# A change to a kernel

A Trainium2 kernel in Tile for eight cores. Each change is traced through the code before it is run; then its result is given, and at the end why.

## The inputs

From the reference program:

~~~python
D_MODEL = 1024
BATCH = 1
SEQ = 512
DEPTH = 2
DEC_BATCH = 1
DEC_SEQ = 256
PAST_LEN = 128
N_META = 16
BLOCK = 128
WINDOW = 128
N_HEADS = 8
N_KV_HEADS = 2
GQA_GROUP = N_HEADS // N_KV_HEADS
HEAD_DIM = 64
Q_DIM = N_HEADS * HEAD_DIM
KV_DIM = N_KV_HEADS * HEAD_DIM
POOL_DIM = D_MODEL // 2
POOL_WINDOWS = (2, 4, 8, 16)
N_POOL_GROUPS = len(POOL_WINDOWS)
POOL_GROUP = POOL_DIM // N_POOL_GROUPS
IN_DIM = Q_DIM + 2 * KV_DIM + POOL_DIM
MIX_DIM = Q_DIM + POOL_DIM
N_FOURIER_GROUPS = 4
FOURIER_GROUP = D_MODEL // N_FOURIER_GROUPS
D_FF = 2816
N_EVEN = (DEPTH + 1) // 2
N_ODD = DEPTH // 2
EPS = 1e-6
NEG_INF = -1e30
kernel_name = "hybrid_bidir_swa_pool_fnet_encoder"
_drawn_inputs = setup_float32
def setup_float32(seed: int = 0) -> dict:
    key = jax.random.key(0)
    ks = jax.random.split(key, 20)
    f32 = jnp.float32
    def nrm(k, shape, scale):
        return jax.random.normal(k, shape, f32) * scale
    def gain(k, shape):
        return 1.0 + 0.02 * jax.random.normal(k, shape, f32)
    return {
        "x_prompt": nrm(ks[0], (BATCH, SEQ, D_MODEL), 1.0),
        "x_sample": nrm(ks[1], (DEC_BATCH, DEC_SEQ, D_MODEL), 1.0),
        "meta_tokens": nrm(ks[2], (N_META, D_MODEL), 1.0),
        "norm_ffn1": gain(ks[3], (DEPTH, D_MODEL)),
        "ffn1_w_gate": nrm(ks[4], (DEPTH, D_MODEL, D_FF), D_MODEL ** -0.5),
        "ffn1_w_up": nrm(ks[5], (DEPTH, D_MODEL, D_FF), D_MODEL ** -0.5),
        "ffn1_w_down": nrm(ks[6], (DEPTH, D_FF, D_MODEL), D_FF ** -0.5),
        "norm_mix": gain(ks[7], (DEPTH, D_MODEL)),
        "w_in_ap": nrm(ks[8], (N_EVEN, D_MODEL, IN_DIM), D_MODEL ** -0.5),
        "attn_sink": nrm(ks[9], (N_EVEN, N_HEADS), 0.5),
        "pool_w": nrm(ks[10], (N_EVEN, N_POOL_GROUPS, POOL_GROUP, POOL_GROUP), POOL_GROUP ** -0.5),
        "pool_scale": gain(ks[11], (N_EVEN, POOL_DIM)),
        "w_out_ap": nrm(ks[12], (N_EVEN, MIX_DIM, D_MODEL), MIX_DIM ** -0.5),
        "w_out_fourier": nrm(ks[13], (N_ODD, D_MODEL, D_MODEL), D_MODEL ** -0.5),
        "norm_ffn2": gain(ks[14], (DEPTH, D_MODEL)),
        "ffn2_w_gate": nrm(ks[15], (DEPTH, D_MODEL, D_FF), D_MODEL ** -0.5),
        "ffn2_w_up": nrm(ks[16], (DEPTH, D_MODEL, D_FF), D_MODEL ** -0.5),
        "ffn2_w_down": nrm(ks[17], (DEPTH, D_FF, D_MODEL), D_FF ** -0.5),
        "norm_final": gain(ks[18], (D_MODEL,)),
    }
def setup_float32(seed=0):
    import zlib
    import numpy as np
    out = dict(_drawn_inputs(seed))
    spreads = {}
    factors = {'norm_ffn1': 5.222,
     'norm_mix': 3.657,
     'attn_sink': 60.352,
     'pool_scale': 5.024,
     'norm_ffn2': 6.078,
     'norm_final': 8.391}
    for name, (base, spread) in spreads.items():
        noise = np.random.default_rng([zlib.crc32(name.encode()), seed]).standard_normal(out[name].shape)
        drawn = base * np.exp(spread * noise) if base else spread * noise
        out[name] = __import__('jax').numpy.asarray(drawn.astype(out[name].dtype))
    for name, factor in factors.items():
        out[name] = (out[name] * factor).astype(out[name].dtype)
    return out
def setup_inputs():
    return {k: jnp.asarray(v).astype(jnp.bfloat16) for k, v in setup_float32(0).items()}
~~~

## The kernel

This version passes the check below. Parts that the changes do not touch are left out, as marked.

~~~python
import math
import ml_dtypes
import numpy as np
import concourse.bass as bass
import concourse.tile as tile
from concourse import mybir
BF = mybir.dt.bfloat16
F32 = mybir.dt.float32
I32 = mybir.dt.int32
AF = mybir.ActivationFunctionType
ALU = mybir.AluOpType
ALL = ("core_a", "core_b", "hbm")
GROUPS = [list(range(8))]
EPS = 1e-6
D = 1024
FF = 352
MT = [(0, 128), (128, 128), (256, 96)]
CH = [
    dict(name="P1", seq=0, pos=0, T=256, tiles=[(0, 128), (128, 128)]),
    dict(name="P2", seq=0, pos=256, T=272, tiles=[(0, 128), (128, 128), (256, 16)]),
    dict(name="S", seq=1, pos=0, T=272, tiles=[(0, 128), (128, 128), (256, 16)]),
]
SEQS = [528, 272]
SEQ_TILES = [[(128 * i, min(128, L - 128 * i)) for i in range((L + 127) // 128)] for L in SEQS]
# ... lines 25 to 40 left out
def _bf(a):
    return np.ascontiguousarray(np.asarray(a, dtype=np.float64).astype(np.float32).astype(ml_dtypes.bfloat16))
def _dft(n, rows, cols, scale, fn):
    k = (np.outer(rows, cols) % n).astype(np.float64)
    return fn(2 * np.pi * k / n) * scale
def _consts():
# ... lines 47 to 52 left out
    c["slopes"] = np.ascontiguousarray(np.tile((2.0 ** -(np.arange(8) + 1.0))[:, None, None], (1, 128, 1)).astype(np.float32))
# ... lines 54 to 72 left out
    pb = np.zeros((8, 128, nt, 144))
    for r in range(8):
        w = (2, 4, 8, 16)[r // 2]
        j = 0
        for s, L in enumerate(SEQS):
            B = np.zeros((L, L))
# ... lines 79 to 90 left out
def kernel(tc, ins, outs):
    nc = tc.nc
    cst = {k: nc.inline_tensor(v, name="kc_" + k) for k, v in _consts().items()}
    pools = []
    def pool(name, bufs, psum=False):
        cm = tc.psum_pool(name=name, bufs=bufs) if psum else tc.sbuf_pool(name=name, bufs=bufs)
        pools.append(cm)
        return cm.__enter__()
    P = pool("persist", 1)
    X = pool("xload", 3)
    W = pool("work", 3)
    W2 = pool("work2", 2)
    PG = pool("pg", 2, True)
    PD = pool("pd", 3, True)
    PM = pool("pm", 1, True)
    def dma(out, in_, eng=None):
        return (eng or nc.sync).dma_start(out=out, in_=in_)
    def load(name, shape, dt, src, eng=None, tag=None):
        t = P.tile(shape, dt, name=name, tag=tag, bufs=3) if tag else P.tile(shape, dt, name=name)
        dma(t[:], src, eng)
        return t
    def x_rows(ch, off, n):
        src = ins["x_sample"]
        a = ch["pos"] + off
        parts = []
        if a < 16:
            parts.append((0, 16 - a, ins["meta_tokens"][a:16, :]))
            parts.append((16 - a, n - (16 - a), src[0, 0 : a + n - 16, :]))
        else:
            parts.append((0, n, src[0, a - 16 : a - 16 + n, :]))
        return parts
    xt = {}
    def load_x(ci):
        for ti, (o, n) in enumerate(CH[ci]["tiles"]):
            t = X.tile([128, D], BF, name="xt", tag="xt", bufs=6)
            for p0, pn, src in x_rows(CH[ci], o, n):
                dma(t[p0 : p0 + pn, :], src)
            xt[ci, ti] = t
    wg, wu, wd = {}, {}, {}
    def load_w(f, l, which):
        k = (f, l)
        if which == "g":
            wg[k] = load("wg%d%d" % k, [128, 8, FF], BF, ins["ffn%d_w_gate" % f][l].rearrange("(k p) f -> p k f", p=128), tag="wg")
        elif which == "u":
            wu[k] = load("wu%d%d" % k, [128, 8, FF], BF, ins["ffn%d_w_up" % f][l].rearrange("(k p) f -> p k f", p=128), tag="wu")
        else:
            t = P.tile([128, 3, D], BF, name="wd%d%d" % k, tag="wd", bufs=3)
            src = ins["ffn%d_w_down" % f][l]
            dma(t[:, 0:2, :], src[0:256, :].rearrange("(k p) f -> p k f", p=128))
            dma(t[0:96, 2, :], src[256:352, :])
            wd[k] = t
    ident = P.tile([128, 128], BF, name="ident")
    grow = P.tile([8, 128], BF, name="grow")
    growb = P.tile([9, 128], BF, name="growb")
    gcol = P.tile([128, 17], F32, name="gcol")
    grow1 = P.tile([1, 128], BF, name="grow1")
    gcol1 = P.tile([128, 1], F32, name="gcol1")
    tiny = P.tile([1, 2], F32, name="tiny")
# ... lines 149 to 156 left out
    xs = [P.tile([128, 3, 128], BF, name="xs%d" % i) for i in range(2)]
    gcol0 = P.tile([128, 9], F32, name="gcol0")
# ... lines 159 to 171 left out
    zeros = P.tile([128, 512], BF, name="zeros")
    nc.vector.memset(zeros[:], 0.0)
    ones = P.tile([128, 1], BF, name="ones")
    nc.vector.memset(ones[:], 1.0)
    hb = [P.tile([128, 8, c["T"] + 4], BF, name="hb" + c["name"]) for c in CH]
    own = [P.tile([128, c["T"] + 4], BF, name="own" + c["name"]) for c in CH]
    send = [P.tile([128, 8, c["T"]], BF, name="send" + c["name"]) for c in CH]
    recv = [P.tile([128, 8, c["T"]], BF, name="recv" + c["name"]) for c in CH]
    h = [P.tile([128, c["T"]], F32, name="h" + c["name"]) for c in CH]
    rbc = [None] * 3
    rtok = [None] * 3
    bg = []
    owner = []
    vt = [P.tile([128, 3], F32, name="v" + c["name"]) for c in CH]
    def drip(n=1):
        for _ in range(min(n, len(bg))):
            bg.pop(0)()
    def flush():
        drip(len(bg))
        del owner[:]
    def merge(old):
        new = bg[:]
        del bg[:]
        while old or new:
            if old:
                bg.append(old.pop(0))
            if new:
                bg.append(new.pop(0))
    def rsqrt_steps(v, outs_):
        d = {}
        def t(k, dt=F32):
            d[k] = W2.tile([128, 3], dt, name="n" + k, tag="n" + k)
            return d[k]
        def f1():
            nc.vector.tensor_single_scalar(t("s", I32)[:], v[:].bitcast(I32), 1, op=ALU.logical_shift_right)
        def f2():
            nc.vector.tensor_scalar(t("y")[:].bitcast(I32), d["s"][:], -1.0, float(0x5F3759DF), op0=ALU.mult, op1=ALU.add)
        def f3():
            nc.vector.tensor_tensor(t("a")[:], d["y"][:], d["y"][:], op=ALU.mult)
        def f4():
            nc.vector.tensor_tensor(t("b")[:], d["a"][:], v[:], op=ALU.mult)
        def f5():
            nc.vector.tensor_scalar(t("c")[:], d["b"][:], 0.375, -1.25, op0=ALU.mult, op1=ALU.add)
        def f6():
            nc.vector.tensor_tensor(t("d")[:], d["c"][:], d["b"][:], op=ALU.mult)
        def f7():
            for o in outs_:
                nc.vector.scalar_tensor_tensor(o[:], in0=d["d"][:], scalar=1.875, in1=d["y"][:], op0=ALU.add, op1=ALU.mult)
        return [f1, f2, f3, f4, f5, f6, f7]
    def finish_stats(ci):
        owner.append(ci)
        r = W.tile([128, 3], F32, name="rt", tag="rt%d" % ci, bufs=2)
        rh = W.tile([128, 3], BF, name="rh", tag="rh%d" % ci, bufs=2)
        rtok[ci] = (r, rh)
        bg.extend(rsqrt_steps(vt[ci], [rh, r]))
    def seed_stats(ci, src):
        bg.append(lambda: nc.vector.tensor_scalar(vt[ci][:], src[:], 1.0 / D, EPS, op0=ALU.mult, op1=ALU.add))
    def prep_gains():
        ps = PM.tile([128, 16], F32, name="psg0", tag="pm")
        nc.tensor.matmul(ps[:, :8], grow[:], ident[:8, :8], start=True, stop=True)
        nc.vector.tensor_copy(gcol0[:, :8], ps[:, :8])
    def prep_gain0():
        ps = PG.tile([128, 512], F32, name="psg2", tag="g")
        nc.tensor.matmul(ps[:, 0:1], grow[:], ident[:8, bass.ds(pid_p, 1)], start=True, stop=True)
        nc.vector.tensor_copy(gcol0[:, 8:9], ps[:, 0:1])
    def prep_gains2():
        ps = PM.tile([128, 16], BF, name="psg1", tag="pm")
        nc.tensor.transpose(ps[:, :9], growb[:], ident[:9, :9])
        nc.vector.tensor_copy(gcol[:, 8:17], ps[:, :9])
    sst = [P.tile([128, 3], F32, name="ss" + c["name"]) for c in CH]
    for t in sst:
        nc.vector.memset(t[:], 0.0)
    def pro_square(ci, ti):
        n = CH[ci]["tiles"][ti][1]
        x = xt[ci, ti]
        junk = W2.tile([128, D], BF, name="junk", tag="junk")
        if ti == 0:
            nc.vector.tensor_tensor_reduce(junk[:n, :], x[:n, :], x[:n, :], 1.0, 0.0, ALU.mult, ALU.add, sst[ci][:n, ti : ti + 1])
        else:
            nc.scalar.activation(junk[:n, :], x[:n, :], AF.Square, accum_out=sst[ci][:n, ti : ti + 1])
    def pro_stats(ci):
        seed_stats(ci, sst[ci])
        finish_stats(ci)
    def pro_transpose(ci, ti):
        o, n = CH[ci]["tiles"][ti]
        x = xt[ci, ti]
        ps = PD.tile([128, 8, 128], BF, name="pst", tag="pd")
        ps2 = PG.tile([128, 8, 128], BF, name="pst2", tag="u") if ti == 1 else ps
        for k in range(8):
            nc.tensor.transpose((ps if k < 4 else ps2)[:, k, :n], x[:n, 128 * k : 128 * k + 128], ident[:n, :n])
        return ps, ps2
    def pro_evac(ci, ti, ps, k0=0, k1=8):
        o, n = CH[ci]["tiles"][ti]
        if k0 > 0 or k1 == 8:
            nc.vector.tensor_tensor(hb[ci][:, k0:k1, o : o + n], ps[:, k0:k1, :n], gcol0[:, k0:k1].unsqueeze(2).broadcast_to([128, k1 - k0, n]), op=ALU.mult)
            drip()
        else:
            for k in range(k0, k1):
                nc.scalar.activation(hb[ci][:, k, o : o + n], ps[:, k, :n], AF.Copy, scale=gcol0[:, k : k + 1])
    def pro_all(ci):
        nt = len(CH[ci]["tiles"])
        pss = [pro_transpose(ci, t) for t in range(nt)]
        pro_evac(ci, 1, pss[1][0], 0, 4)
        pro_evac(ci, 0, pss[0][0])
        if nt == 3:
            pro_evac(ci, 2, pss[2][0])
        pro_evac(ci, 1, pss[1][1], 4, 8)
    def pro_resid(ci):
        ch = CH[ci]
        ps2 = PM.tile([128, 512], BF, name="pst2", tag="pm") if ci == 2 else PD.tile([128, 512], BF, name="pst2", tag="pd")
        for ti, (o, n) in enumerate(ch["tiles"]):
            src = xt[ci, ti][:n, bass.ds(pid_p * 128, 128)] if ci == 2 else xs[ci][:n, ti, :]
            nc.tensor.transpose(ps2[:, o : o + n], src, ident[:n, :n])
        nc.scalar.copy(h[ci][:], ps2[:, : ch["T"]])
    def exchange_rs(ci):
        with tc.collective(replica_groups=GROUPS, shared_outs=[recv[ci][:]], sems=1, stream="c%d" % ci) as cc:
            inc = cc.remote_dma_broadcast_einops(recv[ci][:], send[ci][:], remote_sem=cc.sems[0], rearrange="R p S f -> S p R f")
            cc.wait_inc(cc.sems[0], inc, acquire=[recv[ci][:]])
    def exchange_ag(ci):
        with tc.collective(replica_groups=GROUPS, shared_outs=[hb[ci][:]], sems=1, stream="c%d" % ci) as cc:
            inc = cc.remote_dma_broadcast_einops(hb[ci][:], own[ci][:], remote_sem=cc.sems[0], repeat="R p f -> S p R f")
            cc.wait_inc(cc.sems[0], inc, acquire=[hb[ci][:]])
    relieve = [False]
    def publish1(ci, gain):
        T = CH[ci]["T"]
        sq = W.tile([128, 272], BF, name="sq", tag="sq")
        nc.scalar.activation(sq[:, :T], h[ci][:], AF.Square)
        if relieve[0]:
            nc.scalar.activation(own[ci][:, :T], h[ci][:], AF.Copy, scale=gain)
        else:
            nc.vector.tensor_scalar(own[ci][:, :T], h[ci][:], gain, None, op0=ALU.mult)
        return sq
    def token_sums(tl, sq, dst):
        ps = PM.tile([128, 4], F32, name="pss", tag="pm")
        nt = len(tl)
        n0 = tl[0][1]
        full = sum(1 for _, n in tl if n == n0)
        for i, (o, n) in enumerate(tl):
            nc.tensor.matmul(ps[:n, i : i + 1], sq[:, o : o + n], ones[:], start=True, stop=True)
        cp = nc.vector.tensor_copy
        cp(dst[:n0, 0:full], ps[:n0, :full])
        if full < nt:
            n = tl[-1][1]
            cp(dst[:n, full:nt], ps[:n, full:nt])
    def publish2(ci, sq, mirrored=False):
        T = CH[ci]["T"]
        if mirrored:
            tl = CH[ci]["tiles"]
            nt = len(tl)
            ps = PM.tile([128, 512], F32, name="pmir", tag="pm") if ci == 2 else PD.tile([128, 512], F32, name="pmir", tag="pd")
# ... lines 322 to 330 left out
            token_sums(CH[ci]["tiles"], sq, own[ci][:, T : T + 4])
        exchange_ag(ci)
    def norm_stats(ci, mix=False):
        T = CH[ci]["T"]
        old = []
        if mix:
            old = bg[:]
            del bg[:]
        else:
            flush()
        sv = W.tile([128, 3], F32, name="nsv", tag="nsv%d" % ci, bufs=2)
        bg.append(lambda: nc.vector.tensor_reduce(sv[:], hb[ci][:, :, T : T + 3].rearrange("p r t -> p t r"), axis=mybir.AxisListType.X, op=ALU.add))
        seed_stats(ci, sv)
        finish_stats(ci)
        merge(old)
    def norm_bc(ci):
        ch = CH[ci]
        if ci in owner:
            flush()
        rh = rtok[ci][1]
        pb = PM.tile([128, 512], F32, name="prb", tag="pm")
        for i, (o, n) in enumerate(ch["tiles"]):
            nc.tensor.matmul(pb[:, o : o + n], rh[:n, i : i + 1].broadcast_to([n, 128]), ident[:n, :n], start=True, stop=True)
        b = W.tile([128, 272], F32, name="rb", tag="rb%d" % ci, bufs=1)
        nc.scalar.copy(b[:, : ch["T"]], pb[:, : ch["T"]])
        rbc[ci] = b
    scl = [0.5] * 3
    def ffn(ci, f, l, tags={}, late=False, gfirst=False, hooks={}, dve_evac=(2, 5), tanh=False):
        scl[ci] = 0.25 if tanh else 0.5
        T = CH[ci]["T"]
        key = (f, l)
        act = W2.tile([128, 3, 272], BF, name="act", tag="act")
        pgs, pus, pds, tg = {}, {}, {}, {}
        def hook(n):
            for fn in hooks.get(n, ()):
                fn()
        def gate(mi):
            m0, mn = MT[mi]
            pgs[mi] = pg = PG.tile([128, 512], F32, name="psg", tag="g")
            for k in range(8):
                if mi == 2 and k == 7:
                    hook("h2")
                nc.tensor.matmul(pg[:mn, :T], wg[key][:, k, m0 : m0 + mn], hb[ci][:, k, :T], start=k == 0, stop=k == 7)
        def up(mi):
            m0, mn = MT[mi]
            pus[mi] = pu = PG.tile([128, 512], F32, name="psu", tag="u")
            for k in range(8):
                nc.tensor.matmul(pu[:mn, :T], wu[key][:, k, m0 : m0 + mn], hb[ci][:, k, :T], start=k == 0, stop=k == 7)
        sg = {}
        def et(mi):
            m0, mn = MT[mi]
            sg[mi] = s = W.tile([128, 272], F32, name="sg", tag="sg")
            t = W.tile([128, 272], F32, name="tg", tag="tg")
            nc.vector.tensor_tensor(t[:mn, :T], pgs[mi][:mn, :T], rbc[ci][:mn, :T], op=ALU.mult)
            drip()
            if tanh:
                tg[mi] = t
                nc.scalar.activation(s[:mn, :T], t[:mn, :T], AF.Tanh, scale=0.5)
            else:
                nc.scalar.activation(s[:mn, :T], t[:mn, :T], AF.Silu)
        def eu(mi):
            m0, mn = MT[mi]
            if tanh:
                u = W.tile([128, 272], F32, name="sg2", tag="sg2")
                nc.vector.scalar_tensor_tensor(u[:mn, :T], in0=sg[mi][:mn, :T], scalar=1.0, in1=tg[mi][:mn, :T], op0=ALU.add, op1=ALU.mult)
                drip()
                sg[mi] = u
            nc.vector.tensor_tensor(act[:mn, mi, :T], pus[mi][:mn, :T], sg[mi][:mn, :T], op=ALU.mult)
            drip()
        def down(m, k0, k1):
            if k0 == 0:
                if m in tags:
                    pds[m] = PG.tile([128, 512], F32, name="psd", tag=tags[m])
                elif m < 3 or m > 4:
                    pds[m] = PD.tile([128, 512], F32, name="psd", tag="pd")
                else:
                    pds[m] = PG.tile([128, 512], F32, name="psd", tag="gu"[m - 3])
            for ki in range(k0, k1):
                kn = MT[ki][1]
                nc.tensor.matmul(pds[m][:, :T], wd[key][:kn, ki, 128 * m : 128 * m + 128], act[:kn, ki, :T], start=ki == 0, stop=ki == 2)
        def evac(m):
            if m in dve_evac:
                nc.vector.tensor_copy(send[ci][:, m, :], pds[m][:, :T])
                drip()
            else:
                nc.scalar.copy(send[ci][:, m, :], pds[m][:, :T])
# ... lines 417 to 463 left out
    def reduce_a(ci):
        T = CH[ci]["T"]
        a = W2.tile([128, 4, 272], BF, name="ra", tag="ra", bufs=1)
        nc.vector.tensor_tensor(a[:, :, :T], recv[ci][:, 0:4, :], recv[ci][:, 4:8, :], op=ALU.add)
        drip()
        b = W2.tile([128, 2, 272], BF, name="rb2", tag="rb2", bufs=1)
        nc.vector.tensor_tensor(b[:, :, :T], a[:, 0:2, :T], a[:, 2:4, :T], op=ALU.add)
        drip()
        half[ci] = b
    def reduce_steps(ci):
        T = CH[ci]["T"]
        st = {}
        def s0():
            st["a"] = a = W2.tile([128, 4, 272], BF, name="ra", tag="ra", bufs=1)
            nc.vector.tensor_tensor(a[:, :, :T], recv[ci][:, 0:4, :], recv[ci][:, 4:8, :], op=ALU.add)
            drip()
        def s1():
            st["b"] = b = W2.tile([128, 2, 272], BF, name="rb2", tag="rb2", bufs=1)
            nc.vector.tensor_tensor(b[:, :, :T], st["a"][:, 0:2, :T], st["a"][:, 2:4, :T], op=ALU.add)
            drip()
        def s2():
            st["c"] = c = W2.tile([128, 272], F32, name="rc", tag="rc", bufs=1)
            nc.vector.tensor_tensor(c[:, :T], st["b"][:, 0, :T], st["b"][:, 1, :T], op=ALU.add)
            drip()
        def s3():
            st["d"] = d = W2.tile([128, 272], F32, name="rd", tag="rd", bufs=1)
            nc.vector.scalar_tensor_tensor(d[:, :T], in0=st["c"][:, :T], scalar=scl[ci], in1=rbc[ci][:, :T], op0=ALU.mult, op1=ALU.mult)
            drip()
        def s4():
            nc.vector.tensor_tensor(h[ci][:], h[ci][:], st["d"][:, :T], op=ALU.add)
            drip()
        return s0, s1, s2, s3, s4
    def reduce_b(ci, kind):
        T = CH[ci]["T"]
        b = half[ci]
        c = W2.tile([128, 272], F32, name="rc", tag="rc", bufs=1)
        nc.vector.tensor_tensor(c[:, :T], b[:, 0, :T], b[:, 1, :T], op=ALU.add)
        drip()
        if kind == "ffn":
            d = W2.tile([128, 272], F32, name="rd", tag="rd", bufs=1)
# ... lines 504 to 510 left out
    w_in = P.tile([128, 8, 256], BF, name="w_in")
    w_o = P.tile([128, 8, 128], BF, name="w_o")
    w_pg = P.tile([128, 4, 128], BF, name="w_pg")
    wpl = P.tile([128, 4, 128], BF, name="wpl")
    wplT = P.tile([128, 4, 128], BF, name="wplT")
    negd = P.tile([128, 384], BF, name="negd")
    bias = P.tile([128, 384], F32, name="abias")
    slp1 = P.tile([128, 1], F32, name="slp1")
    sinkb = P.tile([128, 1], BF, name="sinkb")
    sink = P.tile([128, 1], F32, name="sink")
    poolb = P.tile([128, 8, 144], BF, name="poolb")
    sbufs = [P.tile([128, 385], F32, name="s_%d" % i) for i in range(3)]
    def load_in():
        wi = ins["w_in_ap"][0]
        offs = [pid_s * 64, (pid_s // 4) * 64 + 512, (pid_s // 4) * 64 + 640, pid_s * 64 + 768]
        for q in range(4):
            dma(w_in[:, :, 64 * q : 64 * q + 64], wi[:, bass.ds(offs[q], 64)].rearrange("(k p) f -> p k f", p=128))
    def load_mixer():
        gate_tile(w_o)
        wo = ins["w_out_ap"][0]
        dma(w_o[0:64, :, :], wo[0:512, :].rearrange("(r p) f -> p r f", p=64))
        dma(w_pg[:], wo[512:1024, :].rearrange("(g p) f -> p g f", p=128))
        dma(wpl[:], ins["pool_w"][0].rearrange("g c d -> c g d"))
        dma(negd[:], cst["pdist"][:, :])
        dma(slp1[:], cst["slopes"][bass.ds(pid_s, 1), :, :].rearrange("o p q -> (o p) q"))
        dma(grow1[:], ins["norm_ffn1"][1:2, bass.ds(pid_s * 128, 128)])
        dma(sinkb[:], ins["attn_sink"][0:1, 0:1].broadcast_to([128, 1]))
        dma(poolb[:], cst["poolb"][bass.ds(pid_s, 1), :, :, :].rearrange("o p t q -> (o p) t q"))
    def prep_mixer():
        pt = PG.tile([128, 5, 128], BF, name="wplT", tag="g")
        for g in range(4):
            nc.tensor.transpose(pt[:, g, :], wpl[:, g, :], ident[:])
        nc.tensor.transpose(pt[:, 4, 0:1], grow1[:], ident[:1, :1])
        for g in range(4):
            nc.scalar.activation(wplT[:, g, :], pt[:, g, :], AF.Copy, scale=gcol[:, G_PS + g : G_PS + g + 1])
        nc.scalar.copy(gcol1[:], pt[:, 4, 0:1])
    def prep_mixer1():
        nc.vector.tensor_scalar(bias[:], negd[:], slp1[:], None, op0=ALU.mult)
        nc.vector.tensor_scalar(sink[:], sinkb[:], -1.0, None, op0=ALU.mult)
        for s in sbufs:
            nc.vector.tensor_copy(s[:, 384:385], sink[:])
    def prep_mixer2():
        for hf in range(2):
            pw = PD.tile([128, 4, 128], F32, name="pwc", tag="pd")
            for q in range(4):
                r = 4 * hf + q
                nc.tensor.matmul(pw[64:128, q, :], wplT[:, r // 2, 64 * (r % 2) : 64 * (r % 2) + 64], w_pg[:, r // 2, :], start=True, stop=True)
            nc.scalar.copy(w_o[64:128, 4 * hf : 4 * hf + 4, :], pw[64:128])
    qT = [P.tile([64, L], BF, name="qT%d" % s) for s, L in enumerate(SEQS)]
    kT = [P.tile([64, L], BF, name="kT%d" % s) for s, L in enumerate(SEQS)]
    vu = [[P.tile([128, 128], BF, name="vu%d_%d" % (s, i)) for i in range(len(SEQ_TILES[s]))] for s in range(2)]
    mixT = [P.tile([128, c["T"]], BF, name="mixT" + c["name"]) for c in CH]
    def in_proj(ci):
        ch = CH[ci]
        T, s, pos = ch["T"], ch["seq"], ch["pos"]
        st = {}
        def qk():
            st["pq"] = pq = PD.tile([128, 512], F32, name="pqk", tag="pd")
            for k in range(8):
                nc.tensor.matmul(pq[:, :T], w_in[:, k, 0:128], hb[ci][:, k, :T], start=k == 0, stop=k == 7)
        def v(i, tag="pd"):
            o, n = ch["tiles"][i]
            st["v", i] = pv = (PD if tag == "pd" else PG).tile([128, 512], F32, name="pvu", tag=tag)
            for k in range(8):
                nc.tensor.matmul(pv[:n, :128], hb[ci][:, k, o : o + n], w_in[:, k, 128:256], start=k == 0, stop=k == 7)
        def ve(i):
            o, n = ch["tiles"][i]
            nc.scalar.activation(vu[s][(pos + o) // 128][:n, :], st["v", i][:n, :128], AF.Copy, scale=rtok[ci][0][:n, i : i + 1])
        def qke():
            pq = st["pq"]
            nc.vector.scalar_tensor_tensor(qT[s][:, pos : pos + T], in0=pq[0:64, :T], scalar=-0.125, in1=rbc[ci][0:64, :T], op0=ALU.mult, op1=ALU.mult)
            drip()
            nc.vector.tensor_tensor(kT[s][:, pos : pos + T], pq[64:128, :T], rbc[ci][64:128, :T], op=ALU.mult)
            drip()
        return qk, v, ve, qke
    class Attn:
        def __init__(self, s, i):
            self.s, self.i = s, i
            L = SEQS[s]
            self.q0, self.qn = SEQ_TILES[s][i]
            self.k0, self.k1 = max(0, self.q0 - 128), min(L, self.q0 + 256)
            self.kn = self.k1 - self.k0
            self.lo = 384 - self.kn
            self.kts = [j for j in range(len(SEQ_TILES[s])) if self.k0 <= SEQ_TILES[s][j][0] < self.k1]
        def score_pe(self, tag="pd"):
            s, qn = self.s, self.qn
            self.ps = (PD if tag == "pd" else PG).tile([128, 512], F32, name="pqk2", tag=tag)
            nc.tensor.matmul(self.ps[:qn, : self.kn], qT[s][:, self.q0 : self.q0 + qn], kT[s][:, self.k0 : self.k1], start=True, stop=True)
        def score(self, sb):
            qn, lo = self.qn, self.lo
            c0 = self.k0 - (self.q0 - 128)
            m = W.tile([128, 1], F32, name="am", tag="am")
            nc.vector.tensor_tensor_reduce(sb[:qn, lo:384], self.ps[:qn, : self.kn], bias[:qn, c0 : c0 + self.kn], 1.0, sink[:qn, :], ALU.add, ALU.min, m[:qn, :])
            drip()
            self.pe = W.tile([128, 385], BF, name="ape", tag="ape")
            self.den = W.tile([128, 1], F32, name="aden", tag="aden")
            nc.scalar.activation(self.pe[:qn, lo:385], sb[:qn, lo:385], AF.Exp, bias=m[:qn, :], scale=-1.0, accum_out=self.den[:qn, :])
        def normalize(self):
            qn, lo = self.qn, self.lo
            rec = W.tile([128, 1], F32, name="arec", tag="arec")
            nc.vector.reciprocal(rec[:qn, :], self.den[:qn, :])
            drip()
            self.pn = W.tile([128, 384], BF, name="apn", tag="apn")
            nc.vector.tensor_scalar(self.pn[:qn, lo:384], self.pe[:qn, lo:384], rec[:qn, :], None, op0=ALU.mult)
            drip()
        def flip(self, tag="pm"):
            s, qn = self.s, self.qn
            pt = {"pm": PM, "pd": PD}.get(tag, PG).tile([128, 3, 128], BF, name="apt", tag=tag)
            self.pT = W.tile([128, 3, 128], BF, name="apT", tag="apT")
# ... lines 620 to 624 left out
            if nf:
                nc.scalar.copy(self.pT[:, :nf, :qn], pt[:, :nf, :qn])
            if nf < len(self.kts):
                kk = SEQ_TILES[s][self.kts[-1]][1]
                nc.scalar.copy(self.pT[:kk, nf, :qn], pt[:kk, nf, :qn])
        def mix(self, tag="u"):
            s, i, qn, q0 = self.s, self.i, self.qn, self.q0
            self.po = po = (PD if tag == "pd" else PG).tile([128, 512], F32, name="apo", tag=tag)
# ... lines 633 to 636 left out
            if i + 1 < len(SEQ_TILES[s]):
                srcs.append((i + 1, 0, qn - 8, 8))
            for a, (j, b0, o0, w) in enumerate(srcs):
                kk = SEQ_TILES[s][j][1]
                nc.tensor.matmul(po[64:128, o0 : o0 + w], vu[s][j][:kk, 64:128], poolb[:kk, base + j, b0 : b0 + w], start=a == 0, stop=a == len(srcs) - 1)
            for a, j in enumerate(self.kts):
                kk = SEQ_TILES[s][j][1]
                nc.tensor.matmul(po[0:64, :qn], vu[s][j][:kk, 0:64], self.pT[:kk, a, :qn], start=a == 0, stop=a == len(self.kts) - 1)
        def put(self):
            ci = 2 if self.s else (0 if self.i < 2 else 1)
            q0 = self.q0 - CH[ci]["pos"]
            nc.scalar.copy(mixT[ci][:, q0 : q0 + self.qn], self.po[:, : self.qn])
    def mix_ag(ci):
        with tc.collective(replica_groups=GROUPS, shared_outs=[recv[ci][:]], sems=1, stream="c%d" % ci) as cc:
            inc = cc.remote_dma_broadcast_einops(recv[ci][:], mixT[ci][:], remote_sem=cc.sems[0], repeat="R p f -> S p R f")
            cc.wait_inc(cc.sems[0], inc, acquire=[recv[ci][:]])
    def out_proj(ci, tag="pd"):
        T = CH[ci]["T"]
        pf = (PD if tag == "pd" else PG).tile([128, 512], F32, name="pso", tag=tag)
        for r in range(8):
            nc.tensor.matmul(pf[:, :T], w_o[:, r, :], recv[ci][:, r, :], start=r == 0, stop=r == 7)
        nc.vector.tensor_tensor(h[ci][:], h[ci][:], pf[:, :T], op=ALU.add)
        drip()
    wf = P.tile([128, 8, 128], BF, name="wf")
    dftf = P.tile([128, 544], BF, name="dftf")
    perm = P.tile([128, 128], BF, name="perm")
    wx = P.tile([4, 128], BF, name="wx")
    wx1 = P.tile([1, 4, 128], BF, name="wx1")
    gx = [P.tile([4, c["T"]], BF, name="gx" + c["name"]) for c in CH]
    esum = P.tile([128, 4, 272], BF, name="esum")
    dftl = [P.tile([128, len(SEQ_TILES[s]), 2, L], BF, name="dftl%d" % s) for s, L in enumerate(SEQS)]
    wcs = P.tile([128, 4, 256], BF, name="wcs")
    ftok = [[P.tile([128, 256], BF, name="ft%d_%d" % (s, i)) for i in range(len(SEQ_TILES[s]))] for s in range(2)]
    def gate_tile(t):
        v = t[:].rearrange("p a b -> p (a b)") if len(t.shape) == 3 else t[:].rearrange("p a b c -> p (a b c)")
        nc.vector.memset(v[0:1, 0:1], 0.0)
    def load_wf():
        gate_tile(wf)
        nc.vector.memset(dftf[0:1, 0:1], 0.0)
        nc.vector.memset(perm[0:1, 0:1], 0.0)
        dma(wf[:], ins["w_out_fourier"][0].rearrange("(k p) f -> p k f", p=128))
        dma(dftf[:], cst["dftf"][:, :])
        dma(perm[:], cst["perm"][bass.ds(pid_s, 1), :, :].rearrange("o p q -> (o p) q"))
    def load_dft(s):
        gate_tile(dftl[s])
        dma(dftl[s][:], cst["dftl%d" % s][:, :, :, :])
    def prep_fourier(cs):
        wv = wf[:].rearrange("p (g k) f -> p g k f", k=2)
        dv = dftf[:, 0:512].rearrange("p (c k m) -> p c k m", c=2, k=2)
        pw = PD.tile([128, 4, 128], F32, name="pwf", tag="pd")
        for k in range(2):
            nc.tensor.matmul(pw[:], dv[:, cs, k, :], wv[:, :, k, :], start=k == 0, stop=k == 1)
        nc.scalar.copy(wcs[:, :, 128 * cs : 128 * cs + 128], pw[:])
    def prep_mid():
        wv = wf[:].rearrange("p (g k) f -> p g k f", k=2)
        dv = dftf[:, 512:544].rearrange("p (k g c) -> p k g c", k=2, g=4)
        pw = PD.tile([128, 512], F32, name="pwx", tag="pd")
        for g in range(4):
            for k in range(2):
                nc.tensor.matmul(pw[:4, :128], dv[:, k, g, :], wv[:, g, k, :], start=g == 0 and k == 0, stop=g == 3 and k == 1)
        nc.scalar.copy(wx[:], pw[:4, :128])
        for g in range(4):
            dma(wx1[:, g, :], wx[g : g + 1, :])
    def fold(ci):
        T = CH[ci]["T"]
        hv = hb[ci][:].rearrange("p (g b) t -> p g b t", b=2)
        if ci > 0:
            dma(gx[ci][:], hv[0:1, :, 1, :T])
        nc.vector.tensor_tensor(esum[:, :, :T], hv[:, :, 0, :T], hv[:, :, 1, :T], op=ALU.add)
        drip()
    def fold_odd(ci):
        T = CH[ci]["T"]
        hv = hb[ci][:].rearrange("p (g b) t -> p g b t", b=2)
        nc.vector.tensor_tensor(hv[:, :, 0, :T], hv[:, :, 0, :T], hv[:, :, 1, :T], op=ALU.subtract)
        drip()
    def fourier1(ci):
        ch = CH[ci]
        s, pos = ch["seq"], ch["pos"]
        flush()
        for i, (o, n) in enumerate(ch["tiles"]):
            pf = PG.tile([128, 512], F32, name="pf1", tag="g" if i % 2 else "u")
            for g in range(4):
                nc.tensor.matmul(pf[:n, :128], esum[:, g, o : o + n], wcs[:, g, :128], start=g == 0, stop=False)
            if ci == 0:
                for g in range(4):
                    nc.tensor.matmul(pf[:n, :128], hb[ci][0:1, 2 * g + 1, o : o + n], wx1[:, g, :], start=False, stop=g == 3)
            else:
                nc.tensor.matmul(pf[:n, :128], gx[ci][:, o : o + n], wx[:], start=False, stop=True)
            for g in range(4):
                nc.tensor.matmul(pf[:n, 128:256], hb[ci][:, 2 * g, o : o + n], wcs[:, g, 128:256], start=g == 0, stop=g == 3)
            nc.scalar.activation(ftok[s][(pos + o) // 128][:n, :], pf[:n, :256], AF.Copy, scale=rtok[ci][0][:n, i : i + 1])
    def fourier2(ci):
        part = fourier2_parts(ci, "pd")
        part(range(len(SEQ_TILES[CH[ci]["seq"]])), True)
    def fourier2_parts(ci, tag):
        ch = CH[ci]
        T, s, pos = ch["T"], ch["seq"], ch["pos"]
        st = {"first": True}
        def go(tiles, last):
            tiles = list(tiles)
            if st["first"]:
                st["pf"] = (PM if tag == "pm" else PD).tile([128, 512], F32, name="pf2", tag=tag)
            pf = st["pf"]
            for i in tiles:
                n = SEQ_TILES[s][i][1]
                for cs in range(2):
                    nc.tensor.matmul(pf[:, :T], ftok[s][i][:n, 128 * cs : 128 * cs + 128], dftl[s][:n, i, cs, pos : pos + T], start=st["first"], stop=last and i == tiles[-1] and cs == 1)
                    st["first"] = False
            if last:
                nc.vector.tensor_tensor(h[ci][:], h[ci][:], pf[:, :T], op=ALU.add)
        return go
    fins = [[(16, 128), (144, 112)], [(0, 91), (91, 91), (182, 90)], [(16, 128), (144, 128)]]
    finw = [260, 388, 276]
    fin = [P.tile([128, w], BF, name="fin%d" % i) for i, w in enumerate(finw)]
    finall = [hb[0], P.tile([128, 8, finw[1]], BF, name="fina1"), hb[2]]
    def fin_init():
        for ci in range(3):
            nc.gpsimd.memset(fin[ci][:], 0.0)
    def fin_pub(ci, sq):
        tl = fins[ci]
        nt = len(tl)
        pt = PD.tile([128, 512], BF, name="pft", tag="pd")
        for i, (o, n) in enumerate(tl):
            nc.tensor.transpose(pt[:n, 128 * i : 128 * i + 128], own[ci][:, o : o + n], ident[:])
        n0 = tl[0][1]
        full = sum(1 for _, n in tl if n == n0)
        nc.scalar.copy(fin[ci][:n0, : 128 * full], pt[:n0, : 128 * full])
        if full < nt:
            n = tl[-1][1]
            nc.scalar.copy(fin[ci][:n, 128 * full : 128 * nt], pt[:n, 128 * full : 128 * nt])
        token_sums(tl, sq, fin[ci][:, 128 * nt : 128 * nt + 4])
        with tc.collective(replica_groups=GROUPS, shared_outs=[finall[ci][:n0]], sems=1, stream="c%d" % ci) as cc:
            inc = cc.remote_dma_broadcast_einops(finall[ci][:n0], fin[ci][:n0], remote_sem=cc.sems[0], repeat="R p f -> S p R f")
            cc.wait_inc(cc.sems[0], inc, acquire=[finall[ci][:n0]])
    identf = P.tile([128, 128], F32, name="identf")
    gfin = P.tile([128, 128], BF, name="gfin")
    facc = P.tile([128, 2], F32, name="facc")
    def fin_init2():
        nc.vector.memset(facc[:], 0.0)
        nc.vector.memset(epst[:], EPS)
        nc.vector.memset(gfin[0:1, 0:1], 0.0)
        dma(gfin[:], ins["norm_final"][:].rearrange("(o p) -> o p", o=1).broadcast_to([128, 128]))
        nc.scalar.copy(identf[:], ident[:])
    epst = P.tile([128, 1], F32, name="epst")
    halves = [fins[0][0], fins[0][1]]
    FW = 130
    def flat(t, a, n, w):
        return t[:].rearrange("p a b -> p (a b)")[:, a : a + n * w].rearrange("p (a b) -> p a b", a=n)
    hs = [flat(send[0], 0, 8, 128), flat(send[0], 1024, 8, 112)]
    hr = [flat(recv[0], 0, 8, 128), flat(recv[0], 1024, 8, 112)]
    hf = [fin[0][:, 0:FW], fin[0][:, FW : 2 * FW]]
    ha = [flat(hb[0], 0, 8, FW), flat(hb[0], 8 * FW, 8, FW)]
    ptl = {}
    def ffn_last(f, l, hooks):
        ci = 0
        T = CH[ci]["T"]
        c0 = halves[0][0]
        key = (f, l)
        act = W2.tile([128, 3, 272], BF, name="act", tag="act")
        pgs, pus, sg = {}, {}, {}
        def hook(n):
            for fn in hooks.get(n, ()):
                fn()
        def proj(w, mi, tag, d):
            m0, mn = MT[mi]
            d[mi] = p = PG.tile([128, 512], F32, name="psl", tag=tag)
            for k in range(8):
                nc.tensor.matmul(p[:mn, c0:T], w[key][:, k, m0 : m0 + mn], hb[ci][:, k, c0:T], start=k == 0, stop=k == 7)
        def et(mi):
            mn = MT[mi][1]
            s = W.tile([128, 272], F32, name="sg", tag="sg")
            t = W.tile([128, 272], F32, name="tg", tag="tg")
            nc.vector.tensor_tensor(t[:mn, c0:T], pgs[mi][:mn, c0:T], rbc[ci][:mn, c0:T], op=ALU.mult)
            drip()
            nc.scalar.activation(s[:mn, c0:T], t[:mn, c0:T], AF.Silu)
            sg[mi] = s
        def es(mi):
            mn = MT[mi][1]
            u = W.tile([128, 272], F32, name="sg2", tag="sg2")
            nc.vector.scalar_tensor_tensor(u[:mn, c0:T], in0=sg[mi][:mn, c0:T], scalar=0.5, in1=rbc[ci][:mn, c0:T], op0=ALU.mult, op1=ALU.mult)
            drip()
            sg[mi] = u
        def eu(mi):
            mn = MT[mi][1]
            nc.vector.tensor_tensor(act[:mn, mi, c0:T], pus[mi][:mn, c0:T], sg[mi][:mn, c0:T], op=ALU.mult)
            drip()
        def down(p, q, a, k0, k1):
            o, n = halves[a]
            for j in range(4):
                m = 4 * q + j
                for ki in range(k0, k1):
                    kn = MT[ki][1]
                    nc.tensor.matmul(p[:, j, :n], wd[key][:kn, ki, 128 * m : 128 * m + 128], act[:kn, ki, o : o + n], start=ki == 0 and j == 0, stop=ki == 2 and j == 3)
        def evac(p, q, a):
            n = halves[a][1]
            (nc.vector.tensor_copy if q else nc.scalar.copy)(hs[a][:, 4 * q : 4 * q + 4, :], p[:, :, :n])
# ... lines 833 to 856 left out
        pd = {(0, q): PD.tile([128, 4, 128], F32, name="pdl", tag="pd") for q in range(2)}
# ... lines 858 to 860 left out
        for a in range(2):
            if a:
                pd[1, 0] = PD.tile([128, 4, 128], F32, name="pdl", tag="pd")
                pd[1, 1] = PG.tile([128, 4, 128], F32, name="pdl", tag="g")
# ... lines 865 to 871 left out
        for a in range(2):
            o, n = halves[a]
            ptl[a] = PG.tile([128, 512], F32, name="ptl", tag="u")
            nc.tensor.matmul(ptl[a][:n, :128], h[0][:, o : o + n], identf[:], start=True, stop=False)
    def fin_half(a):
        o, n = halves[a]
        pt = ptl[a]
        for r in range(8):
            nc.tensor.matmul(pt[:n, :128], hr[a][:, r, :], ident[:], start=False, stop=r == 7)
        j = W2.tile([128, D], BF, name="junk", tag="junk")
        nc.scalar.activation(j[:n, :128], pt[:n, :128], AF.Square, accum_out=facc[:n, a : a + 1])
        nc.vector.tensor_tensor(hf[a][:n, 0:128], pt[:n, :128], gfin[:n, :], op=ALU.mult)
        nc.vector.tensor_copy(hf[a][:, 128:129], facc[:, a : a + 1])
        with tc.collective(replica_groups=GROUPS, shared_outs=[ha[a]], sems=1, stream="f%d" % a) as cc:
            inc = cc.remote_dma_broadcast_einops(ha[a], hf[a], remote_sem=cc.sems[0], repeat="R p f -> S p R f")
            cc.wait_inc(cc.sems[0], inc, acquire=[ha[a]])
    def out_halves():
        tl = [[W.tile([128, 1], F32, name="hv%d" % q, tag="hv%d%d" % (q, a), bufs=1) for q in range(4)] for a in range(2)]
# ... lines 890 to 894 left out
        for a in range(2):
            o, n = halves[a]
            r = tl[a][3]
            ot = X.tile([128, D], BF, name="ot", tag="xt", bufs=6)
# ... lines 899 to 903 left out
    def fin_stats(ci, last=False):
        nt = len(fins[ci])
        n0 = fins[ci][0][1]
        r = W.tile([128, 3], F32, name="rf", tag="rf%d" % ci, bufs=1)
        sv = W.tile([128, 3], F32, name="fsv", tag="fsv%d" % ci, bufs=1)
        rtok[ci] = (r, None)
        flush()
        part = finall[ci][:n0, :, 128 * nt : 128 * nt + nt]
        bg.append(lambda: nc.vector.tensor_reduce(sv[:n0, :nt], part.rearrange("p r t -> p t r"), axis=mybir.AxisListType.X, op=ALU.add))
        if last:
            rt = W.tile([128, 3], F32, name="frt", tag="frt%d" % ci, bufs=1)
# ... lines 915 to 919 left out
    def fin_out(ci, engs, only=None):
        flush()
        for i, (o, n) in enumerate(fins[ci]):
            if only is not None and i != only:
                continue
            ot = X.tile([128, D], BF, name="ot", tag="xt", bufs=6)
# ... lines 926 to 937 left out
    def pub(ci, kind, gain):
        st = {}
        def b():
            reduce_b(ci, "ffn" if kind in ("fin", "four") else kind)
        def c():
            st["sq"] = publish1(ci, gain)
        def d():
            publish2(ci, st["sq"], kind == "four")
        def e():
            fin_pub(ci, st["sq"])
        return (lambda: reduce_a(ci)), b, c, (e if kind == "fin" else d)
    def col(i):
        return gcol[:, i : i + 1]
    def later(f, l, q):
        def go():
# ... lines 953 to 955 left out
            tile_ = P.tile([128, w, D if q == "d" else FF], BF, name="%s%d%d" % (t, f, l), tag=t, bufs=3)
# ... lines 957 to 967 left out
    def steady(prev, kind, gain, nxt, load=(), extra={}):
        hk = {}
        if prev is not None:
            a, b, c, d = pub(prev, kind, gain)
            hk = {"u1": [a] + list(load), "g2": [b], "m2": [c], "d1": [d]}
        if nxt is not None:
            hk["u0"] = [lambda: norm_stats(nxt)]
        for k, v in extra.items():
            hk[k] = hk.get(k, []) + v
        return hk
    def table(fn):
        nc.scalar.activation(tiny[:, 1:2], tiny[:, 0:1], fn)
    def warm(n):
        ps = PM.tile([128, 512], F32, name="pwarm", tag="pm")
        for _ in range(n):
            nc.tensor.matmul(ps[:], zeros[:, 0:128], zeros[:], start=True, stop=True)
    A = [Attn(0, i) for i in range(5)] + [Attn(1, i) for i in range(3)]
    turn = {t: k for k, t in enumerate((5, 6, 7, 4, 3, 2, 1, 0))}
    def seq(*fns):
        def go():
            for f in fns:
                f()
        return go
    def S(t):
        return lambda: A[t].score(sbufs[turn[t] % 3])
    def K(t, tag="pd"):
        return lambda: A[t].score_pe(tag)
    def Z(t):
        return lambda: A[t].normalize()
    def F(t, tag="pm"):
        return lambda: A[t].flip(tag)
    def N(t):
        return seq(A[t].normalize, A[t].flip)
    def hot(n):
        def go():
            for _ in range(n):
                ps = PD.tile([128, 512], F32, name="phot", tag="pd")
                nc.tensor.matmul(ps[:], zeros[:, 0:128], zeros[:], start=True, stop=True)
        return go
    def M(t, tag="u"):
        return lambda: A[t].mix(tag)
    def U(t):
        return lambda: A[t].put()
    def NS(ci):
        return lambda: norm_stats(ci)
    def NB(ci):
        return lambda: norm_bc(ci)
    def MA(ci):
        return lambda: mix_ag(ci)
    def mixed(ci, first, gain):
        st = {}
        def c():
            st["sq"] = publish1(ci, gain)
        return (lambda: first(ci)), c, (lambda: publish2(ci, st["sq"]))
    def early(prev, kind, gain, extra={}, last="g2"):
        a, b, c, d = pub(prev, kind, gain)
        hk = {"u0": [a], "m0": [b], "u1": [c], last: [d]}
        for k, v in extra.items():
            hk[k] = hk.get(k, []) + v
        return hk
    def run():
# ... lines 1029 to 1040 left out
        p = [mixed(ci, pro_resid, gcol0[:, 8:9]) for ci in range(2)]
        ffn(2, 1, 0, late=True, gfirst=True, hooks={
            "m0": [p[1][0]], "u1": [p[1][1]], "g2": [p[0][0]], "m2": [p[1][2], p[0][1]],
            "d0": [p[0][2], load_mixer], "d3": [lambda: pro_resid(2)],
            "d4": [NS(1)], "d5": [lambda: drip(2)], "d6": [lambda: drip(2)], "d7": [lambda: drip(2)]}, dve_evac=(1, 4, 6))
        a, b, c, d = pub(2, "ffn", col(G_MIX[0]))
        r0, r1, r2, r3, r4 = reduce_steps(2)
        ffn(1, 1, 0, tags={5: "g", 6: "u"}, late=True, hooks={
            "g0": [flush, prep_gains2],
            "u0": [r0], "m0": [r1], "u1": [NS(0), r2], "m1": [r3], "g2": [r4],
            "m2": [c, prep_mixer], "d0": [d], "end": [lambda: table(AF.Exp)],
            "d1": [prep_mixer1], "d2": [lambda: norm_stats(2, mix=True)], "d3": [lambda: drip(2)], "d4": [lambda: drip(2)], "d5": [lambda: drip(2)],
            "d6": [lambda: drip(2)], "d7": [lambda: drip(4)]})
        fin_init()
        ip = [in_proj(c) for c in range(3)]
# ... lines 1056 to 1058 left out
        vs = [f for i in range(3) for f in (lambda i=i: v(i, "g" if i == 2 else "pd"), lambda i=i: ve(i))]
        relieve[0] = True
        ffn(0, 1, 0, tanh=True, dve_evac=(1, 4, 6), hooks={
            "g0": [prep_mixer2, qk, load_wf, later(2, 0, "g"), later(2, 0, "u"), later(2, 0, "d")], "u0": [a, NB(2), qke, vs[0], vs[1]], "m0": [b, vs[2], vs[3], vs[4], vs[5], K(5), S(5), K(6)],
            "u1": [S(6), c, K(7)], "m1": [Z(5), S(7)], "g2": [d, Z(6), Z(7)], "m2": [F(5, "g"), F(6), F(7, "pd")], "n1": [M(5), U(5)], "n2": [M(6), U(6)], "n3": [M(7, "g"), U(7), MA(2)],
            "d2": [NS(1), drip],
            "d3": [lambda: drip(2)], "d4": [lambda: drip(2)], "d5": [lambda: drip(2)], "d6": [lambda: drip(2)], "d7": [lambda: drip(2)]})
        a, b, c, d = pub(0, "ffn", col(G_MIX[0]))
        qk1, v1, ve1, qke1 = ip[1]
        qk0, v0, ve0, qke0 = ip[0]
        vs0 = [f for i in range(2) for f in (lambda i=i: v0(i), lambda i=i: ve0(i))]
        relieve[0] = False
        out_proj(2)
        oc[2]()
# ... lines 1073 to 1088 left out
        c()
        ffn(2, 2, 0, late=True, tanh=True, dve_evac=(0, 1, 2, 5), hooks={
            "g0": [S(4), S(3)], "p1": [d, Z(4), Z(3)], "p2": [F(4, "pd")],
            "u0": [NS(0), lambda: drip(4), later(1, 1, "g"), later(1, 1, "u")],
            "u1": [M(4, "pd"), qk0, lambda: drip(2), lambda: v0(0, "g"), lambda: v0(1, "u"), NB(0), U(4), lambda: ve0(0), qke0, lambda: ve0(1)],
            "m1": [F(3, "pd")], "h2": [K(2), S(2), K(1), S(1)],
            "g2": [M(3, "pd"), U(3), K(0), Z(2), S(0)], "m2": [F(2), Z(1)], "n0": [Z(0)], "n2": [M(2, "g"), U(2), MA(1)],
            "n4": [F(1)], "d0": [F(0, "u")], "d2": [M(1, "pd"), U(1)], "d4": [M(0, "pd"), U(0), MA(0), lambda: out_proj(1, "g"), oc[1]], "d7": [od[1]]})
        prep_fourier(1)
        table(AF.Silu)
# ... lines 1099 to 1102 left out
        a, b, c, d = pub(2, "ffn", gcol1[:])
        r0, r1, r2, r3, r4 = reduce_steps(2)
        ffn(1, 2, 0, late=True, hooks={
            "g0": [od[0], lambda: drip(9)], "p1": [r0, r1], "u0": [r2, later(1, 1, "d"), later(2, 1, "g")], "u1": [r3], "m1": [NS(0)], "g2": [r4], "m2": [c], "d1": [d]})
        ffn(0, 2, 0, tags={5: "g", 6: "u"}, hooks=steady(1, "ffn", gcol1[:], 2, extra={"g0": [lambda: load_dft(1), lambda: load_dft(0)]}))
        ffn(2, 1, 1, tags={5: "g", 6: "u"}, hooks=steady(0, "ffn", gcol1[:], 1, load=[later(2, 1, "u")]))
        ffn(1, 1, 1, tags={5: "g", 6: "u"}, hooks=steady(2, "four", col(G_MIX[1]), 0, load=[later(2, 1, "d")]))
        f2, fc, fd = zip(*[mixed(c, fourier2, col(G_F2[1])) for c in range(3)])
        a, b, c, d = pub(1, "four", col(G_MIX[1]))
        r0, r1, r2, r3, r4 = reduce_steps(1)
        ffn(0, 1, 1, tags={7: "g"}, hooks={
            "g0": [NS(2)], "u0": [lambda: fold(2), lambda: fold_odd(2)], "u1": [r0], "m1": [r1, lambda: fourier1(2), r2, r3, r4, c],
            "g2": [d], "m2": [f2[2], fc[2]], "d0": [lambda: fold(1)], "d1": [fd[2], NS(1)], "d6": [lambda: fold_odd(1)]})
        fourier1(1)
        norm_stats(2)
        flush()
        a, b, c, d = pub(0, "four", col(G_MIX[1]))
        halfp2 = fourier2_parts(1, "pm")
        ffn(2, 2, 1, tags={5: "g", 6: "u"}, late=True, dve_evac=(0, 1, 3, 5), hooks={
            "g0": [a, b, c, fin_init2], "p2": [d], "m1": [NS(0), drip, lambda: fold(0), lambda: fold_odd(0)], "g2": [lambda: drip(2)], "m2": [flush], "n2": [lambda: fourier1(0)],
            "d0": [lambda: halfp2((2, 3, 4), False)], "d3": [lambda: halfp2((0, 1), True), fc[1]], "d6": [fd[1]]})
        f2[0]()
        fc[0]()
        norm_stats(1)
        hot(2)()
        a, b, c, d = pub(2, "fin", col(G_FIN))
        r0, r1, r2, r3, r4 = reduce_steps(2)
        ffn(1, 2, 1, tags={5: "g", 6: "u"}, late=True, hooks={"g0": [fd[0]], "p1": [flush], "p2": [r0, r1], "u0": [r2], "u1": [r3], "m1": [NS(0)], "g2": [r4], "m2": [c], "d3": [d]})
        r0, r1, r2, r3, r4 = reduce_steps(1)
        a, b, c, e = pub(1, "fin", col(G_FIN))
        ffn_last(2, 1, {
            "g0": [lambda: fin_stats(2), drip], "x0": [lambda: drip(2)],
            "u1": [r0], "e2": [r1], "m2": [lambda: fin_out(2, "aa", 0), r2, r3], "d0": [r4, c], "d1": [e, lambda: table(AF.Sqrt)]})
        hot(2)()
        fin_half(0)
        fin_out(2, "vv", 1)
        fin_half(1)
        fin_stats(1, last=True)
        fin_out(1, "vva")
        out_halves()
    ET = mybir.EngineType
# ... lines 1144 to 1148 left out
~~~

## The check

Each version is built for the chip and then run in the instruction-level simulator with its race detector on. The run must end, and the outputs must be finite and agree with the reference within bounds. A version can fail by a data race, a semaphore race, a deadlock, NaN or inf, wrong values, a read of memory that it has not written, or a refusal by the build. The simulator fills memory that was never written with NaN and refuses most reads of bytes that still belong to an earlier tile. Tile gives a tile its slot at its first write; tiles of one tag take their slots in the order in which the code first writes them, while other ready work may be reordered; a deadlock over slots is found when the kernel is built. The race detector takes semaphore waits and drains, with what follows from them, as order. Queue order serves between TensorE's matmuls and transposes, except in the row-tile case below; on another engine it does not order a compute instruction's write after an earlier compute instruction's read, whatever the distance. It also counts as data races, when nothing orders them, two engines on one PSUM bank and 32-partition quadrant, reads included; two matmuls from different row tiles of one tiling mode into one bank and quadrant; and two Pool instructions in which different Q7 cores both read or both write the same 16 partitions, the cores being counted from each operand's start partition. A wait on an engine's compute instruction covers its earlier compute instructions. Most reads of SBUF or PSUM bytes last written under another tensor's name are refused, padding included.

## Change 1, to the kernel above

~~~diff
--- before.py
+++ after.py
@@ -725,8 +725,31 @@
             for g in range(4):
                 nc.tensor.matmul(pf[:n, 128:256], hb[ci][:, 2 * g, o : o + n], wcs[:, g, 128:256], start=g == 0, stop=g == 3)
             nc.scalar.activation(ftok[s][(pos + o) // 128][:n, :], pf[:n, :256], AF.Copy, scale=rtok[ci][0][:n, i : i + 1])
+    fa = {}
+    def f1a(ci):
+        T = CH[ci]["T"]
+        pa = PG.tile([128, 512], F32, name="pfa", tag="u")
+        pb = PG.tile([128, 512], F32, name="pfb", tag="g")
+        fa[ci] = t = W2.tile([128, 2, 272], BF, name="fa", tag="fa", bufs=1)
+        for g in range(4):
+            nc.tensor.matmul(pa[:, :T], wcs[:, g, 0:128], esum[:, g, :T], start=g == 0, stop=False)
+        nc.tensor.matmul(pa[:, :T], wx[:], gx[ci][:, :T], start=False, stop=True)
+        nc.scalar.copy(t[:, 0, :T], pa[:, :T])
+        for g in range(4):
+            nc.tensor.matmul(pb[:, :T], wcs[:, g, 128:256], hb[ci][:, 2 * g, :T], start=g == 0, stop=g == 3)
+        nc.vector.tensor_copy(t[:, 1, :T], pb[:, :T])
+    def f1b(ci, eng="aaa"):
+        ch = CH[ci]
+        s, pos = ch["seq"], ch["pos"]
+        flush()
+        pf = PD.tile([128, 3, 256], BF, name="pfb2", tag="pd")
+        for c in range(2):
+            for i, (o, n) in enumerate(ch["tiles"]):
+                nc.tensor.transpose(pf[:n, i, 128 * c : 128 * c + 128], fa[ci][:, c, o : o + n], ident[:])
+        for i, (o, n) in enumerate(ch["tiles"]):
+            nc.scalar.activation(ftok[s][(pos + o) // 128][:n, :], pf[:n, i, :], AF.Copy, scale=rtok[ci][0][:n, i : i + 1])
     def fourier2(ci):
-        part = fourier2_parts(ci, "pd")
+        part = fourier2_parts(ci, "pm" if ci == 2 else "pd")
         part(range(len(SEQ_TILES[CH[ci]["seq"]])), True)
     def fourier2_parts(ci, tag):
         ch = CH[ci]
@@ -1111,15 +1134,15 @@
         a, b, c, d = pub(1, "four", col(G_MIX[1]))
         r0, r1, r2, r3, r4 = reduce_steps(1)
         ffn(0, 1, 1, tags={7: "g"}, hooks={
-            "g0": [NS(2)], "u0": [lambda: fold(2), lambda: fold_odd(2)], "u1": [r0], "m1": [r1, lambda: fourier1(2), r2, r3, r4, c],
-            "g2": [d], "m2": [f2[2], fc[2]], "d0": [lambda: fold(1)], "d1": [fd[2], NS(1)], "d6": [lambda: fold_odd(1)]})
-        fourier1(1)
+            "g0": [NS(2)], "u0": [lambda: fold(2), lambda: fold_odd(2)], "u1": [r0], "m1": [r1, lambda: f1a(2), r2, r3, r4, c],
+            "g2": [d], "m2": [lambda: f1b(2)], "n2": [f2[2], fc[2]], "d0": [lambda: fold(1)], "d2": [fd[2], NS(1)], "d6": [lambda: fold_odd(1)]})
+        f1a(1)
         norm_stats(2)
         flush()
         a, b, c, d = pub(0, "four", col(G_MIX[1]))
         halfp2 = fourier2_parts(1, "pm")
         ffn(2, 2, 1, tags={5: "g", 6: "u"}, late=True, dve_evac=(0, 1, 3, 5), hooks={
-            "g0": [a, b, c, fin_init2], "p2": [d], "m1": [NS(0), drip, lambda: fold(0), lambda: fold_odd(0)], "g2": [lambda: drip(2)], "m2": [flush], "n2": [lambda: fourier1(0)],
+            "g0": [lambda: f1b(1), a, b, c, fin_init2], "p2": [d], "m1": [NS(0), drip, lambda: fold(0), lambda: fold_odd(0)], "g2": [lambda: drip(2)], "m2": [flush], "n2": [lambda: fourier1(0)],
             "d0": [lambda: halfp2((2, 3, 4), False)], "d3": [lambda: halfp2((0, 1), True), fc[1]], "d6": [fd[1]]})
         f2[0]()
         fc[0]()
~~~

### Trace

**Step 1. The diff in order.**
- Hunk 1a adds `f1a`: PSUM tiles `pfa` (PG tag "u") and `pfb` (PG tag "g"), and an SBUF tile `fa` `[128, 2, 272]` BF with a new W2 tag, bufs=1. It reads `wcs`, `esum`, `wx`, `gx[ci]` and even blocks of `hb[ci]`.
- Hunk 1b adds `f1b`: PSUM tile `pfb2` `[128, 3, 256]` BF (PD "pd"), transposes of `fa`, and scaled copies to `ftok`.
- Hunk 1c sends `fourier2(2)` to PM instead of PD.
- Hunk 2a, in `ffn(0, 1, 1)`: `f1a(2)` at "m1", `f1b(2)` at "m2", `f2[2], fc[2]` moved to "n2", `fd[2], NS(1)` moved from "d1" to "d2".
- Hunk 2b: `f1a(1)` after that call, and `f1b(1)` first in "g0" of `ffn(2, 2, 1)`.

**Step 2. Arithmetic of `f1a`.** The old form was `esum[:, g, o:o+n].T @ wcs[:, g, :128]`, giving [n, 128]. The new form is `wcs[:, g, 0:128].T @ esum[:, g, :T]`, giving [128, T], its transpose. The edge term `wx[:].T @ gx[ci][:, :T]` is [4,128].T @ [4,272], also the transpose of the old one. The sine half uses `wcs[:, g, 128:256]` on `hb[ci][:, 2 * g, :T]`, as before. T is 272 for ci 1 and 2, so an output takes 1088 of 2048 bytes in a bank. In `pa`, g=0 has start=True, g=1..3 and the edge term accumulate, and the edge term stops. `pb` starts at g=0 and stops at g=3. The groups are in different tiles, hence different banks, so neither clears the other's bits.

Does the 4-row matmul collide with the 128-row ones as another row tile? Both operands start at partition 0, so both have row position 0. No second row tile is addressed.

**Step 3. Are the sources written?** `gx[ci]` is written only `if ci > 0` in `fold`; `f1a` is called for 2 and 1 only. For ci=2, `fold(2), fold_odd(2)` run at "u0", before "m1". For ci=1, `fold(1)` is at "d0" and `fold_odd(1)` at "d6", both before the call after the ffn. `esum` is next rewritten by `fold(0)` at "m1" of `ffn(2, 2, 1)`, a write-after-read that Tile tracks. `wx` and `wcs` come from `prep_mid` and `prep_fourier`, which `fourier1` needed at the same point; the `prep_mid` call is in left-out lines.

Every column [0, 272) of `t[:, 0]` and `t[:, 1]` is written, by ScalarE and VectorE, before `f1b` reads up to o+n = 272.

**Step 4. `f1b` by hand.** c=0, i=0: input `fa[:, 0, 0:128]`, output `pf[:128, 0, 0:128]`. i=1 fills column block 1. i=2: input [128, 16], output `pf[:16, 2, 0:128]`. The last trip, c=1, i=2, fills `pf[:16, 2, 128:256]`. With 128 input partitions, `ident[:]` at 128×128 is right. Input and output are both BF.

The tile is 3·256·2 = 1536 bytes, one bank. The Trainium skill's PSUM page says a 2-byte transpose writes slots in pairs and clears the bank's bits without accumulating. Runs here are 128 long and start at multiples of 256 bytes, so each element lands properly, and a cleared bit cannot harm earlier transposes.

Only after all six transposes does ScalarE read `pf[:n, i, :]`, and only rows `:n`. Rows 16 to 127 of block 2 are never read. Tile orders the PE writes and ScalarE reads by bank. The scale `rtok[ci][0][:n, i:i+1]` is per token on the partition, as in the old copy.

The additional bf16 rounding precedes another bf16 rounding of the same value. It adds about one part in 500 at worst per element, unlikely to break a bf16 check.

**Step 5. Is `rtok` current and complete?** `fourier1` flushed at "m1"; `f1a` does not, but reads no `rtok`. `f1b` does flush. For ci=2, `NS(2)` at "g0" sets `rtok[2]`, and the next `norm_stats(2)` follows the ffn. For ci=1, `NS(1)` at "d2" sets `rtok[1]`; the later `norm_stats(2)` and `flush()` leave that entry and complete its steps.

Could `exchange_ag(2)` overwrite `hb[2]` before the stats columns are read? That `tensor_reduce`, queued at "g0", is emitted by the flush in `f1b(2)` at "m2" at the latest, before `fd[2]` at "d2". Likewise `f1a(1)` reads `hb[1]` well before `fd[1]` at "d6" of the following ffn.

**Step 6. Slots.** PSUM tags remain g×2, u×2, pd×3, pm×1, eight banks. At "m1", the old `fourier1(2)` took u, g, u; the new takes one u and one g, each evacuated by a copy traced immediately after. `pfb2` takes pd at "m2", where `fourier2` took one earlier, and its ScalarE reads follow at once, freeing it for later downs.

Could "n2" come while three down tiles hold pd? Then a pd request might wait on evacuations traced later; but `f2[2]` asks for "pm". Its one tile is released by the `h` addition ending `go`, before `token_sums` asks for pm in `fd[2]`. No cycle appears in PM. `f1b(1)` at "g0" meets pd tiles whose evacuations belong to the finished ffn.

`fa` has one buffer: `fa[2]` is last read at "m2", and `fa[1]` is first written after the ffn. That rotates in order.

**Step 7. Hook names and order.** `f2[2]` needs `ftok[1]` tiles 0 to 2, which `f1b(2)` fills at "m2"; `halfp2((2, 3, 4), False)` at "d0" needs tiles 2, 3 and 4, and `f1b(1)` writes (256+o)//128 = 2, 3, 4 at "g0". The hook loop is partly left out. "n2" is used with late=False in `ffn(0, 1, 0)` and without tanh in `ffn(2, 2, 1)`, which makes firing here likely; its absence would surface as a missing `st["sq"]`.

**Step 8. Space.** `fa` adds 2·272·2 = 1088 bytes per partition. Padding each tile to 32 bytes, the printed ones sum as follows.
- FFN weights: 16896 + 16896 + 18432 = 52224.
- Small early tiles, `xs`, `zeros`, `ones`: about 3640, to 55864.
- `hb` 12992, `own` 1696, `send` and `recv` 25600, `h` 3200, stats 192: to 99544.
- Mixer tiles 18624; `qT`/`kT` 3200, `vu` 2048, `mixT` 1600: to 125016.
- Fourier tiles 28416; `fin` and `fina1` 8128; `identf`, `gfin`, `facc`, `epst` 832: to 162392.
- `xt` 12288; W tags about 23104; W2 tags about 13184: to about 210968.

With `fa`, this is about 212056. The skill's SBUF page puts usable space at about 208 KiB, 212992 bytes. About 936 bytes remain for any tiles in the left-out lines, whose sizes are unknown. The printed tiles fit; a refusal here is possible but not shown.

**Step 9. Neighbours on the engines.** VectorE's `tensor_copy` from `pb` reads one PSUM operand and writes SBUF. ScalarE reads `pa`, another bank. No GpSimd or DMA instruction is added, and no collective's semaphore or stream changes; the moved `fd[2]` keeps stream "c2". Tile supplies the waits for each new read and write.

**Step 10. Weighing.** The riskiest new read is `pf[:n, i, :]` with `rtok[ci][0]` in `f1b`. It closes by `flush()` and by all transposes preceding the copies. The remaining doubts are SBUF space, which any left-out tiles decide, and the unseen "n2" placement. No fault is established on the printed lines; the forecast is a pass, with a build refusal over space as the leading alternative.

Verdict before the run: it passes the check (chance of passing: 73 in 100).

### Result

The version passed the check.

## Why change 1 passed

A near version deadlocked:

~~~text
concourse.bass_interp.DeadlockException: Deadlock detected!
Tile pf2_2362 (needed by I-2363, InstMatmult from kernel.py::766) is waiting for a slot of tag 'pd' of pool 'pd' (bufs=3); all of that tag's slots are held by psd_2353, psd_2356, psd_2359.
If the tiles on a line above must be live at the same time, raise bufs= for their tag or give some of them another tag.
Core 0, ins I-2364, InstMatmult from kernel.py::766 deadlocked waiting for instruction I-2363, InstMatmult from kernel.py::766 to start in instruction I-2364
Core 0, ins I-2365, InstMatmult from kernel.py::766 deadlocked waiting for instruction I-2364, InstMatmult from kernel.py::766 to start in instruction I-2365
[cut]
~~~

From that version to this one:

~~~diff
--- before.py
+++ after.py
@@ -750,5 +750,5 @@
             nc.scalar.activation(ftok[s][(pos + o) // 128][:n, :], pf[:n, i, :], AF.Copy, scale=rtok[ci][0][:n, i : i + 1])
     def fourier2(ci):
-        part = fourier2_parts(ci, "pd")
+        part = fourier2_parts(ci, "pm" if ci == 2 else "pd")
         part(range(len(SEQ_TILES[CH[ci]["seq"]])), True)
     def fourier2_parts(ci, tag):
~~~

The riskiest place is the move of `f2[2]` from "m2" to "n2" of `ffn(0, 1, 1, tags={7: "g"}, ...)`. There the down tiles have begun: `elif m < 3 or m > 4: pds[m] = PD.tile(..., name="psd", tag="pd")` gives m = 0, 1, 2 the pool's three buffers (`PD = pool("pd", 3, True)`).

The near version differs only in `part = fourier2_parts(ci, "pd")`. Its message names `pf2_2362` waiting for tag 'pd', all slots held by `psd_2353`, `psd_2356`, `psd_2359`. Those three likely are m = 0, 1, 2, opened with partial accumulations; their last matmul and their `evac` come later in the code. Under the kernel's `tc.manual_schedule`, which keeps TensorE in written order, the blocked `pf2` matmul stays ahead of the matmuls that would finish them, so no slot can come free: a cycle found while building.

In the passing version `"pm" if ci == 2 else "pd"` sends that tile to PM, of one buffer. No down tile uses "pm", and `go` releases the slot with its `tensor_tensor` into `h[ci]`, before `token_sums` asks for "pm" in `fd[2]`. The rule on slots comes from the code and the message. `f2[0]` keeps "pd" safely: it is called after `ffn(2, 2, 1)` has ended.

On a chip. No chip run of this version is shown, and a pass in the simulator leaves that open.

The trace in hindsight. The forecast was right. Step 6 decided it: it asked whether "n2" could come while three down tiles hold pd, and closed that with `f2[2]` asking for "pm". The near version's message confirms the first half, and the pass the second.

Step 8 is loose rather than shown: "about 210968" rests on "about" subtotals; the pass settles that the space suffices. One subtotal is wrong: by the printed shapes the small early tiles, `xs`, `zeros` and `ones` come to 3840 bytes, not about 3640, which lowers the step's remainder from about 936 to about 736 bytes. Step 7 left the "n2" hook to unprinted lines; the near message, with `pf2` blocked behind three `psd` tiles, fits "n2" firing amid the downs. Step 3 left the `prep_mid` call to left-out lines; the pass settles it. Step 4 understated the extra rounding: bf16 keeps eight significant bits, so one rounding costs up to about one part in 256, not one in 500. It stayed within bounds in the run.

To carry over. When a hook that opens a PSUM tile moves into the stretch where split accumulations are open, count the slots of its tag held by tiles whose finishing matmuls come later on TensorE, and check that its own tag is free there.
